# A change to a kernel

A Trainium2 kernel in Tile. Each change is traced through the code before it is run; then its result is given, and at the end why.

## The inputs

From the reference program:

~~~python
D_MODEL = 1024
BATCH = 1
SEQ = 1024
DEPTH = 2
DEC_BATCH = 1
DEC_SEQ = 32
PAST_LEN = 256
CHUNK = 64
Q_BLOCK = 128
PLE_DIM = 256
D_FF = 4 * D_MODEL
MLA_HEADS = 8
MLA_NOPE = 64
MLA_ROPE = 32
MLA_V = 64
MLA_Q_LORA = 384
MLA_KV_LORA = 256
MLA_SCALE = (MLA_NOPE + MLA_ROPE) ** -0.5
RET_HEADS = 8
RET_DK = 32
RET_DV = 64
D_MIX = MLA_HEADS * MLA_V + RET_HEADS * RET_DV
ROPE_THETA = 10000.0
EPS = 1e-6
NEG = -1e30
IN_SPLITS = (MLA_Q_LORA, MLA_KV_LORA, MLA_ROPE, RET_HEADS * RET_DK, RET_HEADS * RET_DK,
             RET_HEADS * RET_DV, RET_HEADS * RET_DV)
D_IN = sum(IN_SPLITS)
kernel_name = "hybrid_mla_retention_streaming_step"
_drawn_inputs = setup_inputs
def setup_inputs(seed: int = 0) -> dict:
    key = jax.random.key(seed)
    ks = jax.random.split(key, 24)
    f32 = jnp.float32
    def nrm(k, shape, scale=1.0):
        return jax.random.normal(k, shape, f32) * scale
    def gain(k, shape):
        return 1.0 + 0.05 * jax.random.normal(k, shape, f32)
    return {
        'x_prompt': nrm(ks[0], (BATCH, SEQ, D_MODEL)),
        'x_sample': nrm(ks[1], (DEC_BATCH, DEC_SEQ, D_MODEL)),
        'cache_ckv': nrm(ks[2], (DEPTH, DEC_BATCH, PAST_LEN, MLA_KV_LORA)),
        'cache_krope': nrm(ks[3], (DEPTH, DEC_BATCH, PAST_LEN, MLA_ROPE)),
        'state_ret': nrm(ks[4], (DEPTH, DEC_BATCH, RET_HEADS, RET_DK, RET_DV)),
        'p_prompt': nrm(ks[5], (DEPTH, BATCH, SEQ, PLE_DIM)),
        'p_sample': nrm(ks[6], (DEPTH, DEC_BATCH, DEC_SEQ, PLE_DIM)),
        'norm_mix_w': gain(ks[7], (DEPTH, D_MODEL)),
        'w_in': nrm(ks[8], (DEPTH, D_MODEL, D_IN), D_MODEL ** -0.5),
        'q_norm_w': gain(ks[9], (DEPTH, MLA_Q_LORA)),
        'w_uq': nrm(ks[10], (DEPTH, MLA_Q_LORA, MLA_HEADS * (MLA_NOPE + MLA_ROPE)), MLA_Q_LORA ** -0.5),
        'kv_norm_w': gain(ks[11], (DEPTH, MLA_KV_LORA)),
        'w_ukv': nrm(ks[12], (DEPTH, MLA_KV_LORA, MLA_HEADS * (MLA_NOPE + MLA_V)), MLA_KV_LORA ** -0.5),
        'ret_gn_w': gain(ks[13], (DEPTH, RET_HEADS * RET_DV)),
        'w_out': nrm(ks[14], (DEPTH, D_MIX, D_MODEL), D_MIX ** -0.5),
        'norm_ffn_w': gain(ks[15], (DEPTH, D_MODEL)),
        'w_ff1': nrm(ks[16], (DEPTH, D_MODEL, D_FF), D_MODEL ** -0.5),
        'w_ff2': nrm(ks[17], (DEPTH, D_FF, D_MODEL), D_FF ** -0.5),
        'norm_ple_w': gain(ks[18], (DEPTH, D_MODEL)),
        'w_ple_gate': nrm(ks[19], (DEPTH, D_MODEL, D_MODEL), D_MODEL ** -0.5),
        'w_ple_proj': nrm(ks[20], (DEPTH, PLE_DIM, D_MODEL), PLE_DIM ** -0.5),
        'final_norm_w': gain(ks[21], (D_MODEL,)),
    }
def setup_inputs(seed=0):
    import zlib
    import numpy as np
    out = dict(_drawn_inputs(seed))
    spreads = {}
    factors = {'q_norm_w': 8.0, 'norm_ple_w': 7.07}
    for name, (base, spread) in spreads.items():
        noise = np.random.default_rng([zlib.crc32(name.encode()), seed]).standard_normal(out[name].shape)
        drawn = base * np.exp(spread * noise) if base else spread * noise
        out[name] = __import__('jax').numpy.asarray(drawn.astype(out[name].dtype))
    for name, factor in factors.items():
        out[name] = (out[name] * factor).astype(out[name].dtype)
    return out
~~~

## The kernel

This version passes the check below. Parts that the changes do not touch are left out, as marked.

~~~python
import heapq
import math
from contextlib import ExitStack
import numpy as np
import concourse.bass as bass
import concourse.tile as tile
from concourse import mybir
from concourse._compat import with_exitstack
from concourse.masks import make_identity
F16 = mybir.dt.float16
F32 = mybir.dt.float32
AF = mybir.ActivationFunctionType
ALU = mybir.AluOpType
AX = mybir.AxisListType
P = 128
D = 1024
SEQ = 1024
DSEQ = 32
PAST = 256
NTOK = SEQ + DSEQ
DEPTH = 2
KT = D // P
QL = 384
KVL = 256
RP = 32
NH = 8
NOPE = 64
DV = 64
RDK = 32
EPS = 1e-6
PLE = 256
DFF = 4096
SA = 32.0
SW = 64.0
UN = 1.0 / (SA * SW)
SQ = 2.0
SK = 8.0
SV = 16.0
SP = math.log(1024.0)
SCALE = (NOPE + RP) ** -0.5
ESC = SCALE / (SQ * SK)
RQ = 4.0
RK = 8.0
RO = RQ * RK * SV
SST = RK * SV
TILES = [(i * P, P) for i in range(SEQ // P)] + [(SEQ, DSEQ)]
GROUPS = [(0, 384), (384, 384), (768, 288)]
C_COS, C_SIN, C_DEC, C_G128, C_GIN, C_GP, C_GS, C_MASK, C_N = 0, 288, 576, 592, 594, 596, 598, 600, 728
H_BLK, H_A, H_B, H_N = 0, 512, 640, 704
V_MIX, V_FFN, V_PLE, V_GN, V_L = 0, 8, 16, 24, 28
V_FIN = DEPTH * V_L
V_N = V_FIN + 8
U_Q, U_KV, U_UQ, U_RET, U_UKV, U_OUT, U_FF1, U_FF2, U_GATE, U_PROJ = 0, 8, 16, 22, 46, 50, 66, 130, 194, 210
U_L = 214
class Pipe:
    def __init__(self):
        self.now = 0.0
        self.n = 0
        self.q = []
    def spawn(self, gen, delay=0.0):
        heapq.heappush(self.q, (self.now + delay, self.n, gen))
        self.n += 1
    def _step(self):
        t, n, gen = heapq.heappop(self.q)
        self.now = max(self.now, t)
        d = next(gen, None)
        if d is not None:
            heapq.heappush(self.q, (self.now + d, n, gen))
    def poll(self):
        while self.q and self.q[0][0] <= self.now:
            self._step()
    def wait(self, done):
        while not done():
            self._step()
    def drain(self):
        while self.q:
            self._step()
@with_exitstack
def kernel_body(ctx, tc, xT, pT, wts, vecs, qnw, kvnw, cf, ch, cckT, ckrT, st_in,
                       yT, ckv_p, kr_p, st_p, ckv_s, kr_s, st_s):
    nc = tc.nc
    cpool = ctx.enter_context(tc.tile_pool(name="cpool", bufs=1))
    arena = ctx.enter_context(tc.tile_pool(name="arena", bufs=24))
    wpool = ctx.enter_context(tc.tile_pool(name="wpool", bufs=14))
    spool = ctx.enter_context(tc.tile_pool(name="spool", bufs=2))
    tpool = ctx.enter_context(tc.tile_pool(name="tpool", bufs=12))
    ppool = ctx.enter_context(tc.tile_pool(name="ppool", bufs=2))
    mpool = ctx.enter_context(tc.tile_pool(name="mpool", bufs=8))
    ps_mm = ctx.enter_context(tc.tile_pool(name="ps_mm", bufs=2, space=bass.MemoryType.PSUM))
    ps_mx = ctx.enter_context(tc.tile_pool(name="ps_mx", bufs=2, space=bass.MemoryType.PSUM))
    ps_st = ctx.enter_context(tc.tile_pool(name="ps_st", bufs=2, space=bass.MemoryType.PSUM))
    ps_o = ctx.enter_context(tc.tile_pool(name="ps_o", bufs=2, space=bass.MemoryType.PSUM))
    pipe = Pipe()
    def bank(kind):
        pool = {"mm": ps_mm, "mx": ps_mx, "st": ps_st, "o": ps_o}[kind]
        return pool.tile([P, 512], F32, tag=kind, name=kind)
    def slot(name):
        return arena.tile([P, 2, NTOK], F16, tag="a", name=name)
    def T(name="t"):
        return tpool.tile([P, 512], F32, tag="t", name=name)
    def U2(name="u"):
        u = tpool.tile([P, 512], F32, tag="t", name=name)
        return u[:, 0:256], u[:, 256:512]
    def PT(name="p"):
        return tpool.tile([P, 2, 512], F16, tag="t", name=name)
    def M(name="m"):
        return mpool.tile([P, 16], F32, tag="m", name=name)
    def mm(out, lhsT, rhs, start, stop):
        tc.keep_in_program_order(nc.tensor.matmul(out, lhsT, rhs, start=start, stop=stop))
        n = 1
        for d in rhs.shape[1:]:
            n *= d
        pipe.now += max(25.0, (4 if rhs.dtype == F32 else 1) * n / 2.4 + 2.5) / 1000.0
    def tr(out, in_, ident):
        tc.keep_in_program_order(nc.tensor.transpose(out, in_, ident))
        pipe.now += 0.11
    h = cpool.tile([P, KT, NTOK], F32, name="h")
    vec = cpool.tile([P, V_N], F32, name="vec")
    c = cpool.tile([P, C_N], F32, name="c")
    c16 = cpool.tile([P, H_N], F16, name="c16")
    wfirst = []
    for g0, gn in [(0, P), (P, P), (2 * P, 384), (640, 416)]:
        nc.sync.dma_start(out=h[:, :, g0:g0 + gn],
                          in_=xT[:, g0:g0 + gn].rearrange("(k p) t -> p k t", p=P))
        if g0 == 0:
            nc.sync.dma_start(out=vec, in_=vecs)
        if g0 == P:
            for k in range(KT):
                if k % 2 == 0:
                    stage = arena.tile([P, 2, 528], F32, tag="a", name="stage")
                nc.sync.dma_start(out=stage[:, k % 2, :QL], in_=wts[0, U_Q + k, :, 0:QL])
                wfirst.append(stage[:, k % 2])
    nc.scalar.dma_start(out=c, in_=cf)
    nc.scalar.dma_start(out=c16, in_=ch)
    id32 = cpool.tile([P, P], F32, name="id32")
    make_identity(nc, id32)
    id16 = cpool.tile([P, P], F16, name="id16")
    nc.vector.tensor_copy(id16, id32)
    ones = cpool.tile([P, P], F32, name="ones")
    nc.vector.memset(ones, 1.0)
    pw = cpool.tile([P, 8], F32, name="pw")
    nc.vector.memset(pw, -0.5)
    cosT = c[:, C_COS:C_COS + 288].rearrange("p (t d) -> p t d", t=9)
    sinT = c[:, C_SIN:C_SIN + 288].rearrange("p (t d) -> p t d", t=9)
    mask = c[:, C_MASK:C_MASK + P]
    blk = c16[:, H_BLK:H_BLK + 512].rearrange("p (h n) -> p h n", h=4)
    am = c16[:, H_A:H_A + P]
    bm = c16[:, H_B:H_B + 64]
    def vcol(i):
        return vec[:, i:i + 1]
    def split_a(hi, lo, src, scale):
        nc.scalar.activation(hi, src, AF.Copy, scale=scale)
        nc.vector.scalar_tensor_tensor(lo, src, scale, hi, op0=ALU.mult, op1=ALU.subtract)
    wcount = [0]
    def load_unit(layer, u, n=512, s=None):
        if s is None:
            s = spool.tile([P, 512], F32, tag="s", name="s")
            nc.sync.dma_start(out=s[:, :n], in_=wts[layer, u, :, 0:n])
        w = wpool.tile([P, 2, 512], F16, tag="w", name="w")
        wcount[0] += 1
        if wcount[0] % 3 == 0:
            nc.vector.tensor_scalar(w[:, 0, :n], s[:, :n], SW, None, op0=ALU.mult)
        else:
            nc.scalar.activation(w[:, 0, :n], s[:, :n], AF.Copy, scale=SW)
        nc.vector.scalar_tensor_tensor(w[:, 1, :n], s[:, :n], SW, w[:, 0, :n],
                                       op0=ALU.mult, op1=ALU.subtract)
        return w
    def three(ps, pairs):
        n = len(pairs)
        for i, (ah, al, bh, bl) in enumerate(pairs):
            mm(ps, ah, bh, start=(i == 0), stop=False)
            mm(ps, ah, bl, start=False, stop=False)
            mm(ps, al, bh, start=False, stop=(i == n - 1))
    def rstd_small(dst, src, n, eps, rows):
        nc.gpsimd.tensor_scalar(src[:rows, :n], src[:rows, :n], eps, None, op0=ALU.add)
        nc.gpsimd.tensor_tensor(dst[:rows, :n], src[:rows, :n], pw[:rows, :n], op=ALU.pow)
    def norm_first(t, xs):
        t0, tn = TILES[t]
        sq = [T("sq0"), T("sq1")]
        for i in range(2):
            nc.scalar.activation(sq[i].rearrange("p (k n) -> p k n", k=4)[:, :, :tn],
                                 h[:, 4 * i:4 * i + 4, t0:t0 + tn], AF.Square)
        yield
        ps = bank("mx")
        for k in range(KT):
            mm(ps[:tn, 0:1], sq[k // 4][:, (k % 4) * P:(k % 4) * P + tn], ones[:, 0:1], start=(k == 0), stop=(k == KT - 1))
        rs = M("rs")
        nc.vector.tensor_scalar(rs[:tn, 0:1], ps[:tn, 0:1], 1.0 / D, EPS, op0=ALU.mult, op1=ALU.add)
        nc.gpsimd.tensor_tensor(rs[:tn, 1:2], rs[:tn, 0:1], pw[:tn, 0:1], op=ALU.pow)
        diag = T("diag")
        nc.vector.tensor_scalar(diag[:tn, :tn], id32[:tn, :tn], rs[:tn, 1:2], SA, op0=ALU.mult, op1=ALU.mult)
        yield
        pb = bank("mx")
        mm(pb[:, :tn], ones[:tn, :], diag[:tn, :tn], start=True, stop=True)
        ys = [T("y0"), T("y1")]
        for k in range(KT):
            y = ys[k // 4][:, (k % 4) * P:(k % 4) * P + tn]
            nc.vector.scalar_tensor_tensor(y, h[:, k, t0:t0 + tn], vcol(V_MIX + k), pb[:, :tn],
                                           op0=ALU.mult, op1=ALU.mult)
            hi = xs[k][:, 0, t0:t0 + tn]
            nc.scalar.activation(hi, y, AF.Copy, scale=1.0)
            nc.gpsimd.tensor_tensor(xs[k][:, 1, t0:t0 + tn], y, hi, op=ALU.subtract)
        yield
    def norm_chain(rng, wbase, xs, done, final=None):
        g0, gn = rng
        acc = [T("acc0"), T("acc1")]
        for k in range(KT):
            a = acc[k % 2][:, :gn]
            if k < 2:
                nc.scalar.activation(a, h[:, k, g0:g0 + gn], AF.Square)
            else:
                sq = T("sq")
                nc.scalar.activation(sq[:, :gn], h[:, k, g0:g0 + gn], AF.Square)
                nc.vector.tensor_tensor(a, a, sq[:, :gn], op=ALU.add)
        yield 6.0
        tl = [(t0 - g0, tn) for t0, tn in TILES if g0 <= t0 < g0 + gn]
        ps = bank("mx")
        nt = len(tl)
        rs = M("rs")
        if tl[-1][1] < P:
            nc.gpsimd.memset(rs, 1.0)
        for j, (o, tn) in enumerate(tl):
            mm(ps[:tn, j:j + 1], acc[0][:, o:o + tn], ones[:, 0:1], start=True, stop=False)
            mm(ps[:tn, j:j + 1], acc[1][:, o:o + tn], ones[:, 0:1], start=False, stop=True)
        nf = nt if tl[-1][1] == P else nt - 1
        nc.vector.tensor_scalar(rs[:, :nf], ps[:, :nf], 1.0 / D, EPS, op0=ALU.mult, op1=ALU.add)
        if nf < nt:
            nc.vector.tensor_scalar(rs[:DSEQ, nf:nt], ps[:DSEQ, nf:nt], 1.0 / D, EPS, op0=ALU.mult, op1=ALU.add)
        nc.gpsimd.tensor_tensor(rs[:, 4:4 + nt], rs[:, :nt], pw[:, :nt], op=ALU.pow)
        diag = T("diag")
        for j, (o, tn) in enumerate(tl):
            nc.vector.tensor_scalar(diag[:tn, o:o + tn], id32[:tn, :tn], rs[:tn, 4 + j:5 + j],
                                    1.0 if final is not None else SA, op0=ALU.mult, op1=ALU.mult)
        yield 2.5
        pb = bank("mx")
        for j, (o, tn) in enumerate(tl):
            mm(pb[:, o:o + tn], ones[:tn, :], diag[:tn, o:o + tn], start=True, stop=True)
        for k in range(KT):
            y = T("y")
            nc.vector.scalar_tensor_tensor(y[:, :gn], h[:, k, g0:g0 + gn], vcol(wbase + k), pb[:, :gn],
                                           op0=ALU.mult, op1=ALU.mult)
            if final is not None:
                nc.sync.dma_start(out=final[k * P:(k + 1) * P, g0:g0 + gn], in_=y[:, :gn])
            else:
                hi = xs[k][:, 0, g0:g0 + gn]
                nc.scalar.activation(hi, y[:, :gn], AF.Copy, scale=1.0)
                eng = nc.vector if k % 2 else nc.gpsimd
                eng.tensor_tensor(xs[k][:, 1, g0:g0 + gn], y[:, :gn], hi, op=ALU.subtract)
        yield 6.0
        done.add(rng)
    def need(done, g):
        pipe.wait(lambda: GROUPS[g] in done)
    def fm_group(ps, wsl, xs, g, nk, order=None):
        g0, gn = GROUPS[g]
        three(ps[:, :gn], [wsl(k) + (xs[k][:, 0, g0:g0 + gn], xs[k][:, 1, g0:g0 + gn])
                           for k in (order or range(nk))])
    def wfm(units):
        def f(k):
            w = units[k // 4]
            o = (k % 4) * P
            return w[:, 0, o:o + P], w[:, 1, o:o + P]
        return f
    rot = [0]
    def any_bank():
        rot[0] = (rot[0] + 1) % 4
        return bank(("mm", "mx", "st", "o")[rot[0]])
    kr_c = cpool.tile([P, 2, PAST], F16, name="kr_c")
    sbar = cpool.tile([P, 2, 64], F32, name="sbar")
    sb16 = cpool.tile([P, 2, 2, 64], F16, name="sb16")
    ck_c = cpool.tile([P, 2, 2, PAST], F16, name="ck_c")
    nwt = cpool.tile([P, QL], F32, name="nwt")
    xs = [slot(f"x{k}") for k in range(KT)]
    xdone = set()
    nf = [norm_first(t, xs) for t in range(len(TILES))]
    for t in (0, 0, 0, 1, 1):
        next(nf[t])
    for L in range(DEPTH):
        vb = L * V_L
        nc.sync.dma_start(out=nwt, in_=qnw[L:L + 1, :].to_broadcast([P, QL]))
        ql = [slot(f"ql{k}") for k in range(3)]
        wu = [load_unit(L, U_Q + k, QL, wfirst[k] if L == 0 else None) for k in range(KT)]
        def ql_chain(t, t0, tn, ps, ql=ql):
            s = M("s")
            junk = T("junk")
            nc.scalar.activation(junk[:tn, :QL], ps[:tn, :QL], AF.Square, scale=QL ** -0.5, accum_out=s[:tn, 0:1])
            r = M("r")
            rstd_small(r, s, 1, EPS / (UN * UN), tn)
            qn = T("qn")
            nc.vector.scalar_tensor_tensor(qn[:tn, :QL], ps[:tn, :QL], r[:tn, 0:1], nwt[:tn], op0=ALU.mult, op1=ALU.mult)
            yield 2.5
            pt = bank("mx")
            for k in range(3):
                tr(pt[:, k * P:k * P + tn], qn[:tn, k * P:(k + 1) * P], id32[:tn, :tn])
            for k in range(3):
                split_a(ql[k][:, 0, t0:t0 + tn], ql[k][:, 1, t0:t0 + tn], pt[:, k * P:k * P + tn], SA)
        for t, (t0, tn) in enumerate(TILES):
            if L > 0:
                need(xdone, t // 3)
            else:
                if t == 0:
                    next(nf[1])
                    next(nf[2])
                if t + 2 < 9:
                    next(nf[t + 2])
                if t + 3 < 9:
                    next(nf[t + 3])
                if t > 0 and t + 1 < 9:
                    next(nf[t + 1])
            ps = bank("mm")
            three(ps[:tn, :QL], [(xs[k][:, 0, t0:t0 + tn], xs[k][:, 1, t0:t0 + tn], wu[k][:, 0, :QL], wu[k][:, 1, :QL])
                                 for k in range(KT)])
            pipe.spawn(ql_chain(t, t0, tn, ps))
            pipe.poll()
        nwt_ = nwt[:, :KVL]
        nc.sync.dma_start(out=nwt_, in_=kvnw[L:L + 1, :].to_broadcast([P, KVL]))
        ck = [slot(f"ck{k}") for k in range(2)]
        krn = slot("kr")
        nc.gpsimd.memset(krn[96:97, 0, :], 1.0)
        nc.gpsimd.memset(krn[96:97, 1, :], 0.0)
        wu = [load_unit(L, U_KV + k, 288) for k in range(KT)]
        def kv_chain(t, t0, tn, ps, ck=ck, krn=krn, L=L):
            s = M("s")
            junk = T("junk")
            nc.scalar.activation(junk[:tn, :KVL], ps[:tn, :KVL], AF.Square, scale=KVL ** -0.5, accum_out=s[:tn, 0:1])
            r = M("r")
            rstd_small(r, s, 1, EPS / (UN * UN), tn)
            cn = T("cn")
            kr = cn[:tn, 288:320]
            nc.scalar.activation(kr, ps[:tn, KVL:288], AF.Copy, scale=UN)
            a1, a2 = cn[:tn, 320:352], cn[:tn, 352:384]
            nc.vector.tensor_tensor(a1, kr, cosT[:tn, t, :], op=ALU.mult)
            nc.vector.tensor_tensor(a2.rearrange("p (s d) -> p s d", s=2),
                                    kr.rearrange("p (s d) -> p s d", s=2)[:, ::-1, :],
                                    sinT[:tn, t, :].rearrange("p (s d) -> p s d", s=2), op=ALU.mult)
            nc.vector.tensor_tensor(cn[:tn, 256:288], a1, a2, op=ALU.add)
            nc.vector.scalar_tensor_tensor(cn[:tn, :KVL], ps[:tn, :KVL], r[:tn, 0:1], nwt_[:tn], op0=ALU.mult, op1=ALU.mult)
            if t < 8:
                nc.sync.dma_start(out=ckv_p[L, t0:t0 + tn, :], in_=cn[:tn, 0:KVL])
                nc.sync.dma_start(out=kr_p[L, t0:t0 + tn, :], in_=cn[:tn, 256:288])
            else:
                nc.sync.dma_start(out=ckv_s[L], in_=cn[:tn, 0:KVL])
                nc.sync.dma_start(out=kr_s[L], in_=cn[:tn, 256:288])
            yield 2.5
            pt = bank("st")
            for k in range(2):
                tr(pt[:, k * P:k * P + tn], cn[:tn, k * P:(k + 1) * P], id32[:tn, :tn])
            tr(pt[0:32, 256:256 + tn], cn[:tn, 256:288], id32[:tn, :tn])
            for k in range(2):
                split_a(ck[k][:, 0, t0:t0 + tn], ck[k][:, 1, t0:t0 + tn], pt[:, k * P:k * P + tn], SA)
            split_a(krn[64:96, 0, t0:t0 + tn], krn[64:96, 1, t0:t0 + tn], pt[0:32, 256:256 + tn], SK)
        for t, (t0, tn) in enumerate(TILES):
            ps = bank("mm")
            three(ps[:tn, :288], [(xs[k][:, 0, t0:t0 + tn], xs[k][:, 1, t0:t0 + tn], wu[k][:, 0, :288], wu[k][:, 1, :288])
                                  for k in range(KT)])
            pipe.spawn(kv_chain(t, t0, tn, ps))
            pipe.poll()
        s = spool.tile([P, 512], F32, tag="s", name="s")
        nc.sync.dma_start(out=s.rearrange("p (k t) -> p k t", k=2), in_=cckT[L].rearrange("(k p) t -> p k t", p=P))
        split_a(ck_c[:, 0], ck_c[:, 1], s.rearrange("p (k t) -> p k t", k=2), SA)
        s = spool.tile([P, 512], F32, tag="s", name="s")
        nc.sync.dma_start(out=s[64:96, :PAST], in_=ckrT[L])
        split_a(kr_c[64:96, 0], kr_c[64:96, 1], s[64:96, :PAST], SK)
        if L == 0:
            nc.gpsimd.memset(kr_c[96:97, 0, :], 1.0)
            nc.gpsimd.memset(kr_c[96:97, 1, :], 0.0)
        Q = [[slot(f"q{p}{i}") for i in range(2)] for p in range(4)]
        wu = [load_unit(L, U_UQ + i, 384) for i in range(6)]
        def q_chain(t, t0, tn, hf, ps, Q=Q):
            qs = T("qs")
            nc.scalar.activation(qs[:tn, :384], ps[:tn, :384], AF.Copy, scale=UN * SQ)
            qv = qs[:tn, :384].rearrange("p (h d) -> p h d", h=4)
            qr = qv[:, :, 64:96]
            ab = T("ab")
            a1 = ab[:tn, 0:128].rearrange("p (h d) -> p h d", h=4)
            a2 = ab[:tn, 128:256].rearrange("p (h s d) -> p h s d", h=4, s=2)
            nc.vector.tensor_tensor(a1, qr, cosT[:tn, t:t + 1, :].to_broadcast([tn, 4, RP]), op=ALU.mult)
            nc.vector.tensor_tensor(a2, qr.rearrange("p h (s d) -> p h s d", s=2)[:, :, ::-1, :],
                                    sinT[:tn, t:t + 1, :].rearrange("p o (s d) -> p o s d", s=2)
                                    .to_broadcast([tn, 4, 2, 16]), op=ALU.mult)
            nc.vector.tensor_tensor(qr, a1, ab[:tn, 128:256].rearrange("p (h d) -> p h d", h=4), op=ALU.add)
            yield 2.0
            pt = bank("st")
            for j in range(4):
                tr(pt[:96, j * P:j * P + tn], qs[:tn, j * 96:(j + 1) * 96], id32[:tn, :tn])
            for i in range(2):
                qp = Q[2 * hf + i]
                src = pt[:96, i * 256:(i + 1) * 256].rearrange("p (h n) -> p h n", h=2)[:, :, :tn]
                split_a(qp[0][:96, :, t0:t0 + tn], qp[1][:96, :, t0:t0 + tn], src, 1.0)
        for t, (t0, tn) in enumerate(TILES):
# ... lines 390 to 396 left out
        def ret_step(hf, t, t0, tn, ps, wvg, mrh, L=L, vb=vb):
# ... lines 398 to 403 left out
            nc.vector.tensor_tensor(v82(r2[:tn]), v82(ps[:tn, :256])[:, :, ::-1, :],
                                    sinT[:tn, t:t + 1, :].rearrange("p o (s d) -> p o s d", s=2)
                                    .to_broadcast([tn, 8, 2, 16]), op=ALU.mult)
            nc.gpsimd.tensor_tensor(r1[:tn], r1[:tn], r2[:tn], op=ALU.add)
            nc.vector.tensor_tensor(v8(qk[:tn]), v8(r1[:tn]),
                                    c[:tn, C_DEC + 8 * hf:C_DEC + 8 * hf + 8].unsqueeze(2).to_broadcast([tn, 8, RP]),
                                    op=ALU.mult)
            kt = ppool.tile([P, 2, 128], F16, tag="kt", name="kt", bufs=3)
            nc.vector.tensor_copy(kt[:tn, 0], qk[:tn, 128:256])
            nc.vector.tensor_tensor(kt[:tn, 1], qk[:tn, 128:256], kt[:tn, 0], op=ALU.subtract)
            vt = ppool.tile([P, 2, 256], F16, tag="vt", name="vt", bufs=2)
# ... lines 415 to 419 left out
            fq = ppool.tile([P, 2, 2, 128], F16, tag="fq", name="fq", bufs=2)
# ... lines 421 to 460 left out
            else:
                nc.vector.tensor_tensor(sbar[:, hf, :], pu[:, 0:64], sbar[:, hf, :], op=ALU.add)
            if t >= 7:
                so = ppool.tile([P, 64], F32, tag="so", name="so")
# ... lines 465 to 474 left out
            mu = M("mu")
            nc.vector.tensor_reduce(mu[:tn, 0:4], v4(po[:tn, :256]), axis=AX.X, op=ALU.add)
            nc.vector.tensor_scalar(mu[:tn, 0:4], mu[:tn, 0:4], 1.0 / DV, None, op0=ALU.mult)
            cen, sq = U2("cen")
            nc.vector.tensor_tensor(v4(cen[:tn]), v4(po[:tn, :256]),
                                    mu[:tn, 0:4].unsqueeze(2).to_broadcast([tn, 4, DV]), op=ALU.subtract)
            nc.scalar.activation(sq[:tn], cen[:tn], AF.Square, scale=DV ** -0.5)
            nc.vector.tensor_reduce(mu[:tn, 4:8], v4(sq[:tn]), axis=AX.X, op=ALU.add)
            r = M("r")
            nc.gpsimd.tensor_scalar(mu[:tn, 4:8], mu[:tn, 4:8], EPS * RO * RO, None, op0=ALU.add)
            nc.gpsimd.tensor_tensor(r[:tn, 0:4], mu[:tn, 4:8], pw[:tn, 0:4], op=ALU.pow)
            nc.gpsimd.tensor_tensor(cen[:tn], cen[:tn], sil[:tn], op=ALU.mult)
# ... lines 487 to 498 left out
        def first(gen):
            d, v = next(gen)
            def rest():
                yield d
                yield from gen
            r = rest()
            next(r)
            return d, v, r
        for hf in range(2):
            ub = U_RET + 12 * hf
            wqk = [load_unit(L, ub + i) for i in range(4)]
            wvg = [load_unit(L, ub + 4 + k) for k in range(KT)]
            mr[2 * hf] = slot(f"mr{2 * hf}")
            mr[2 * hf + 1] = slot(f"mr{2 * hf + 1}")
            for t, (t0, tn) in enumerate(TILES):
                xk = [(xs[k][:, 0, t0:t0 + tn], xs[k][:, 1, t0:t0 + tn]) for k in range(KT)]
                ps = bank("mm")
                three(ps[:tn, :256], [xk[k] + (wqk[k // 2][:, 0, (k % 2) * 256:(k % 2) * 256 + 256],
                                               wqk[k // 2][:, 1, (k % 2) * 256:(k % 2) * 256 + 256]) for k in range(KT)])
                d, (vt, th, sil), gen = first(ret_step(hf, t, t0, tn, ps, wvg, mr[2 * hf:2 * hf + 2]))
                pipe.spawn(gen, d)
                pipe.poll()
                pv = bank("mm")
                three(pv[:tn, :512], [xk[k] + (wvg[k][:, 0, :], wvg[k][:, 1, :]) for k in range(KT)])
                split_a(vt[:tn, 0], vt[:tn, 1], pv[:tn, 0:256], SV * UN)
                nc.scalar.activation(th[:tn], pv[:tn, 256:512], AF.Tanh, scale=0.5 * UN)
                nc.vector.scalar_tensor_tensor(sil[:tn], th[:tn], 1.0, pv[:tn, 256:512], op0=ALU.add, op1=ALU.mult)
                pipe.poll()
        def kv_proj(p, st, L=L, ck=ck, krn=krn):
# ... lines 528 to 531 left out
            VK = [slot(f"v{p}{i}") for i in range(2)]
# ... lines 533 to 567 left out
        def max_pass(p, i, st, Q=Q):
# ... lines 569 to 588 left out
            m16 = ppool.tile([P, 16], F16, tag="m16", name="m16", bufs=2)
            nc.vector.tensor_tensor(mt[:, 4:8], mt[:, 4:8], mt[:, 9:13], op=ALU.max)
            nc.vector.tensor_scalar(m16[:, 0:8], mt[:, 0:8], -1.0, SP / ESC, op0=ALU.mult, op1=ALU.add)
            nc.vector.tensor_scalar(m16[:DSEQ, 8:9], mt[:DSEQ, 8:9], -1.0, SP / ESC, op0=ALU.mult, op1=ALU.add)
            yield
            for b in range(3):
# ... lines 595 to 658 left out
        def o_chain(p, j, o):
            if ma[p] is None:
                ma[p] = slot(f"ma{p}")
            q0 = j * 256
            pt = bank("mm")
            for qq in range(2):
                tr(pt[:, qq * P:(qq + 1) * P], o[:, qq * P:(qq + 1) * P], id32)
            split_a(ma[p][:, 0, q0:q0 + 256], ma[p][:, 1, q0:q0 + 256], pt[:, 0:256], SA / SV)
            yield 0.0
# ... lines 668 to 715 left out
        def chunk(gen):
            next(gen, None)
            pipe.poll()
        def run_all(gen):
            for _ in gen:
                pipe.poll()
        def out_part(ps, w, src, m, g):
            g0, gn = GROUPS[g]
            fm_group(ps, lambda k: (w[:, 0, k * P:(k + 1) * P], w[:, 1, k * P:(k + 1) * P]), src, g, 4)
            hh = h[:, m, g0:g0 + gn]
            nc.vector.scalar_tensor_tensor(hh, ps[:, :gn], UN, hh, op0=ALU.mult, op1=ALU.add)
        def out_ret(L=L):
            un = {}
            for g, m in [(0, m) for m in range(8)] + [(g, m) for m in range(8) for g in (1, 2)]:
                if m not in un:
                    un[m] = load_unit(L, U_OUT + 2 * m + 1)
                out_part(bank("mm"), un[m], mr, m, g)
                yield
# ... lines 734 to 774 left out
        run_all(fill)
        x2 = [slot(f"x2{k}") for k in range(KT)]
        x2done = set()
        un = {}
        for g, (g0, gn) in enumerate(GROUPS):
            for m in range(KT):
                if m not in un:
                    un[m] = load_unit(L, U_OUT + 2 * m)
# ... lines 783 to 788 left out
        for q in range(4):
            rr = [slot(f"r{m}") for m in range(8)]
            if q == 2:
                pp = [slot(f"pp{k}") for k in range(2)]
                for k in range(2):
                    for g0, gn in GROUPS:
                        s = spool.tile([P, 512], F32, tag="s", name="s")
                        nc.sync.dma_start(out=s[:, :gn], in_=pT[L, k * P:(k + 1) * P, g0:g0 + gn])
                        split_a(pp[k][:, 0, g0:g0 + gn], pp[k][:, 1, g0:g0 + gn], s[:, :gn], SA)
            for mb in range(2):
# ... lines 799 to 802 left out
                for g, m in its:
# ... lines 804 to 808 left out
                    ps = any_bank()
                    fm_group(ps, wfm(un[m]), x2, g, KT)
                    a, b = T("ra"), T("rb")
                    nc.scalar.activation(a[:, :gn], ps[:, :gn], AF.Relu, scale=UN)
                    nc.scalar.activation(b[:, :gn], a[:, :gn], AF.Square)
                    nc.vector.tensor_copy(rr[m][:, 0, g0:g0 + gn], b[:, :gn])
                    nc.gpsimd.tensor_tensor(rr[m][:, 1, g0:g0 + gn], b[:, :gn], rr[m][:, 0, g0:g0 + gn], op=ALU.subtract)
                    pipe.poll()
            if q == 3:
                x3 = [slot(f"x3{k}") for k in range(KT)]
            for mb in range(2):
                outer = q == 3 and mb == 1
# ... lines 821 to 823 left out
                for g, m in its:
# ... lines 825 to 827 left out
                    ps = any_bank()
                    fm_group(ps, wfm(un[m]), rr, g, KT)
                    hh = h[:, m, g0:g0 + gn]
                    nc.vector.scalar_tensor_tensor(hh, ps[:, :gn], 1.0 / SW, hh, op0=ALU.mult, op1=ALU.add)
                    pipe.poll()
                    if outer and m == 7:
# ... lines 834 to 836 left out
        if not last:
            xs = [slot(f"x{k}") for k in range(KT)]
            xdone = set()
        for mb in range(2):
# ... lines 841 to 843 left out
            for g, (g0, gn) in enumerate(GROUPS):
                for m in ms:
# ... lines 846 to 850 left out
                    ps = any_bank()
                    fm_group(ps, wfm(un[m]), x3, g, KT)
                    th = T("th")
                    nc.scalar.activation(th[:, :gn], ps[:, :gn], AF.Tanh, scale=0.5 * UN)
                    gt = T("gt")
                    nc.vector.scalar_tensor_tensor(gt[:, :gn], th[:, :gn], 1.0, pj[:, :gn], op0=ALU.add, op1=ALU.mult)
                    hh = h[:, m, g0:g0 + gn]
                    nc.vector.scalar_tensor_tensor(hh, gt[:, :gn], 0.5 * UN, hh, op0=ALU.mult, op1=ALU.add)
                    pipe.poll()
                if mb == 1:
# ... lines 861 to 866 left out
_INS = ["xT", "pT", "wts", "vecs", "qnw", "kvnw", "cf", "ch", "cckT", "ckrT", "st_in"]
_OUTS = [((D, NTOK), "float32"), ((DEPTH, SEQ, KVL), "float32"), ((DEPTH, SEQ, RP), "float32"),
# ... lines 869 to 898 left out
def _units(i):
    f = np.float32
    L = DEPTH
    w = np.zeros((L, U_L, P, 512), f)
    win = i["w_in"].reshape(L, KT, P, -1)
    w[:, U_Q:U_Q + 8, :, :384] = win[..., 0:384]
    w[:, U_KV:U_KV + 8, :, :288] = win[..., 384:672]
# ... lines 906 to 915 left out
    def fm(a):
        K, N = a.shape[1:]
        return a.reshape(L, K // 512, 4, P, N // P, P).transpose(0, 4, 1, 3, 2, 5).reshape(L, -1, P, 512)
# ... lines 919 to 944 left out
def kernel(**inputs):
# ... lines 946 to 950 left out
    for name in _INS:
        a = lay[name]
        arrays[f"in_{name}_dram"] = a
        args.append(nc.dram_tensor(f"in_{name}_dram", a.shape, mybir.dt.from_np(a.dtype), kind="ExternalInput").ap())
    for i, (shape, dtype) in enumerate(_OUTS):
        args.append(nc.dram_tensor(f"out_{i}_dram", shape, mybir.dt.from_np(np.dtype(dtype)), kind="ExternalOutput").ap())
# ... lines 957 to 964 left out
~~~

## The check

Each version is built for the chip and then run in the instruction-level simulator with its race detector on. The run must end, and the outputs must be finite and agree with the reference within bounds. A version can fail by a data race, a semaphore race, a deadlock, NaN or inf, wrong values, a read of memory that it has not written, or a refusal by the build. The simulator fills memory that was never written with NaN and refuses most reads of bytes that still belong to an earlier tile. Tile gives a tile its slot at its first write; tiles of one tag take their slots in the order in which the code first writes them, while other ready work may be reordered; a deadlock over slots is found when the kernel is built. The race detector takes semaphore waits and drains, with what follows from them, as order. Queue order serves between TensorE's matmuls and transposes, except in the row-tile case below; on another engine it does not order a compute instruction's write after an earlier compute instruction's read, whatever the distance. It also counts as data races, when nothing orders them, two engines on one PSUM bank and 32-partition quadrant, reads included; two matmuls from different row tiles of one tiling mode into one bank and quadrant; and two Pool instructions in which different Q7 cores both read or both write the same 16 partitions, the cores being counted from each operand's start partition. A wait on an engine's compute instruction covers its earlier compute instructions. Most reads of SBUF or PSUM bytes last written under another tensor's name are refused, padding included.

## Change 1, to the kernel above

~~~diff
--- before.py
+++ after.py
@@ -177,13 +177,15 @@
     def norm_first(t, xs):
         t0, tn = TILES[t]
         sq = [T("sq0"), T("sq1")]
+        sv = [a.rearrange("p (k n) -> p k n", k=4)[:, :, :tn] for a in sq]
         for i in range(2):
-            nc.scalar.activation(sq[i].rearrange("p (k n) -> p k n", k=4)[:, :, :tn],
-                                 h[:, 4 * i:4 * i + 4, t0:t0 + tn], AF.Square)
+            nc.scalar.activation(sv[i], h[:, 4 * i:4 * i + 4, t0:t0 + tn], AF.Square)
+        nc.vector.tensor_tensor(sv[0], sv[0], sv[1], op=ALU.add)
+        nc.vector.tensor_tensor(sv[0][:, 0:2], sv[0][:, 0:2], sv[0][:, 2:4], op=ALU.add)
         yield
         ps = bank("mx")
-        for k in range(KT):
-            mm(ps[:tn, 0:1], sq[k // 4][:, (k % 4) * P:(k % 4) * P + tn], ones[:, 0:1], start=(k == 0), stop=(k == KT - 1))
+        for k in range(2):
+            mm(ps[:tn, 0:1], sq[0][:, k * P:k * P + tn], ones[:, 0:1], start=(k == 0), stop=(k == 1))
         rs = M("rs")
         nc.vector.tensor_scalar(rs[:tn, 0:1], ps[:tn, 0:1], 1.0 / D, EPS, op0=ALU.mult, op1=ALU.add)
         nc.gpsimd.tensor_tensor(rs[:tn, 1:2], rs[:tn, 0:1], pw[:tn, 0:1], op=ALU.pow)
~~~

### Trace

1. The diff, hunk by hunk.
   - New list `sv`: two views `[P, 4, tn]` of the tpool tiles `sq0` and `sq1` (tag "t", 12 slots). No new tile.
   - The two ScalarE squares write through `sv[i]`.
   - Two VectorE fp32 adds are new, both in place in `sq0`; the first also reads `sq1`.
   - The matmul loop drops from 8 trips to 2, reads `sq[0]` only, writes column 0 of an "mx" bank, and stops at `k == 1`.
   - `pipe.now` advances by six fewer matmuls per call.

2. Are the views the same bytes as before? The old output was `sq[i].rearrange("p (k n) -> p k n", k=4)[:, :, :tn]`, and `sv[i]` is that expression. Taking the view before the first write is the pattern of `U2`, which returns `u[:, 0:256], u[:, 256:512]` before anything is written. Slots go by first write, and those remain the squares, `sq0` then `sq1`.

3. The sum by hand. After the squares, block j of `sq0` holds h_j² and block j of `sq1` holds h_(4+j)², j = 0..3. The first add gives block j = h_j² + h_(4+j)². The second adds blocks 2 and 3 onto 0 and 1: block 0 = k 0, 4, 2, 6; block 1 = k 1, 5, 3, 7. All eight appear once. The matmuls contract the partitions of blocks 0 and 1 against `ones[:, 0:1]`, giving the full sum over 1024. The `1.0 / D` factor still fits. Everything is fp32, so only rounding order changes.

4. Unwritten bytes in the short tile? For t = 0 and t = 4, tn = 128 and the views cover all 512 columns. For t = 8, tn = 32: the squares write columns 0:32, 128:160, 256:288 and 384:416. The adds go through the same `[:, :, :tn]` restriction. The matmuls read `k * P:k * P + tn`, so 0:32 and 128:160. Nothing else is touched, and NaN fill is not reached.

5. Are the adds legal? Operands are fp32 in SBUF, partitions 0 to 127, shapes `[128, 4, tn]` and `[128, 2, tn]`, equal on input and output. Both SBUF inputs start in quadrant 0, so the two-quadrant hang in the Trainium skill's VectorE page does not arise. An output element coincides exactly with its own `in0` element; in the second add `in1` is blocks 2 and 3, disjoint from the output. That page gives `tensor_tensor` no 2-port mode, so no split-half ordering disturbs the in-place form.

6. Ordering around the adds. Does the second add read stale data from the first? The same VectorE page warns that its DRAIN does not make a same-engine read-after-write safe. Here both accesses are to one tracked tile outside any critical section, so Tile records the dependency and emits the wait. ScalarE square to VectorE add, and VectorE add to TensorE read, are also tracked tile dependencies. The later reuse of `sq1`'s slot has to wait for the add, its last reader, since a release depends on all accessors.

7. PSUM group. Trip 0 has `start=True`, trip 1 has `stop=True`; both target `ps[:tn, 0:1]`. The bank gets its bits cleared by the first, the second accumulates. The reader is still `nc.vector.tensor_scalar(rs[:tn, 0:1], ps[:tn, 0:1], ...)`, tracked on the same bank. No other group is open in that bank.

8. Slot deadlock? Each call still takes sq0, sq1, diag, y0, y1 in that order. The release of `sq1` moves from TensorE to VectorE, to an add that requests no slot and depends only on earlier squares. At prologue `(0, 0, 0, 1, 1)` and at t = 0 in the loop, every later first write waits only on instructions already written before it, so no cycle closes.

9. Does the smaller `pipe.now` reorder chains? Each small matmul counts 25 ns, so the loss is 0.15 µs per call. In the q-latent loop, one tile's 24 matmuls count 24 × 162.5 ns = 3.9 µs, already above the chain's `yield 2.5`. Each chain's second half therefore still runs at the next `pipe.poll()`, ahead of the newly spawned one. In the kv loop, 24 × 122.5 ns = 2.94 µs also exceeds 2.5. Afterwards only relative times matter, and those are unchanged; `norm_first` runs only in layer 0.

10. Weighing. No fault was found in values, coverage, ordering or slots. The riskiest new access is the second in-place add, reading what the first has just written on VectorE; Tile's dependency tracking on the `sq0` tile closes it, and `[:, :, :tn]` keeps it on written bytes. No left-out line bears on it. The forecast is that the version passes.

Verdict before the run: it passes the check (chance of passing: 96 in 100).

### Result

The version passed the check.

## Why change 1 passed

A near version read memory that it had not written, or went out of bounds:

~~~text
RuntimeError: Attempt to read data for sbuf tensor sq0_648 (id: 106) accessed memory that's potentially conflicting with
  - sq0_478 (line 100, id: 86)
~~~

From that version to this one:

~~~diff
--- before.py
+++ after.py
@@ -178,9 +178,9 @@
         t0, tn = TILES[t]
         sq = [T("sq0"), T("sq1")]
+        sv = [a.rearrange("p (k n) -> p k n", k=4)[:, :, :tn] for a in sq]
         for i in range(2):
-            nc.scalar.activation(sq[i].rearrange("p (k n) -> p k n", k=4)[:, :, :tn],
-                                 h[:, 4 * i:4 * i + 4, t0:t0 + tn], AF.Square)
-        nc.vector.tensor_tensor(sq[0], sq[0], sq[1], op=ALU.add)
-        nc.vector.tensor_tensor(sq[0][:, 0:256], sq[0][:, 0:256], sq[0][:, 256:512], op=ALU.add)
+            nc.scalar.activation(sv[i], h[:, 4 * i:4 * i + 4, t0:t0 + tn], AF.Square)
+        nc.vector.tensor_tensor(sv[0], sv[0], sv[1], op=ALU.add)
+        nc.vector.tensor_tensor(sv[0][:, 0:2], sv[0][:, 0:2], sv[0][:, 2:4], op=ALU.add)
         yield
         ps = bank("mx")
~~~

The easiest place to break is the last token tile, where `TILES` gives tn = 32. There each square writes 4 × 32 = 128 of the tile's 512 columns: 0:32, 128:160, 256:288 and 384:416. The other 384 hold whatever the slot held before.

`sv = [a.rearrange("p (k n) -> p k n", k=4)[:, :, :tn] for a in sq]` puts squares and adds on the same columns. The second add uses blocks 0:2 and 2:4 of that view, and the matmuls read `k * P:k * P + tn`, so every byte read was written under its own name.

The near version added whole tiles: `nc.vector.tensor_tensor(sq[0], sq[0], sq[1], op=ALU.add)`. Its message says a read for `sq0_648` met bytes of `sq0_478`, an earlier tile. The message does not name the instruction or token tile; likely it is this add in the short tile, since at tn = 128 the squares fill all 512 columns. The deciding rule is the checker's stated one: most reads of bytes last written under another tensor's name are refused.

The sum stays whole: block 0 collects k = 0, 4, 2, 6 and block 1 collects 1, 5, 3, 7, so two matmuls cover all eight. In the near version the stale columns would feed only columns that no matmul reads, so a chip would probably give the same sums (not run).

The trace in hindsight. The forecast was right. Step 4 decided it: it listed the four written column ranges at tn = 32 and matched the adds and matmuls to them, which is exactly what the near version's message turns on. Step 3 closed the other real risk, the coverage of all eight blocks. Step 8 closed the slot question without counting live tiles; the unchanged order of first writes supports it, and the build settles it. The run also settles the ordering of the two in-place adds in step 6 for the race detector. No step rested on a left-out line.

To carry over. When per-block work on a padded tile is folded into wider elementwise operations, check at the shortest tile that each operand covers only the columns written under that tile's name, even if the padding's results are never used.
